# A change to a kernel

A Trainium2 kernel in Tile. Each change is traced through the code before it is run; then its result is given, and at the end why.

## The inputs

From the reference program:

~~~python
D_MODEL = 1024
BATCH = 1
SEQ = 512
DEPTH = 1
ATTN_HEADS = 8
KV_HEADS = 2
HEAD_DIM = 64
GQA_GROUP = ATTN_HEADS // KV_HEADS
ATTN_WIDTH = ATTN_HEADS * HEAD_DIM
KV_WIDTH = KV_HEADS * HEAD_DIM
WINDOW = 128
ATTN_BLOCK = 128
ROPE_DIM = HEAD_DIM // 4
ROPE_THETA = 500000.0
RNN_WIDTH = D_MODEL // 2
RNN_HEADS = 8
RNN_HEAD_DIM = RNN_WIDTH // RNN_HEADS
CONV_WIDTH = 4
LRU_C = 8.0
MIX_WIDTH = ATTN_WIDTH + RNN_WIDTH
IN_WIDTH = ATTN_WIDTH + 2 * KV_WIDTH + 2 * RNN_WIDTH
PEER_HEADS = 8
PEER_N_KEYS = 128
PEER_N_EXPERTS = PEER_N_KEYS * PEER_N_KEYS
PEER_HALF_DIM = 128
PEER_TOPK = 16
PEER_CHUNK = 128
ALPHA = (2.0 * DEPTH) ** 0.25
BETA = (8.0 * DEPTH) ** -0.25
EPS = 1e-5
kernel_name = "hymba_hawk_swa_sink_peer_deepnorm"
_first_inputs = setup_inputs
_narrow_inputs = setup_inputs
~~~

The reference program's inputs, by name, type and shape:

~~~text
x: float32 [1, 512, 1024]
w_in: float32 [1024, 1792]
b_in: float32 [1792]
attn_sinks: float32 [8]
conv_w: float32 [4, 512]
conv_b: float32 [512]
gate_a_w: float32 [8, 64, 64]
gate_a_b: float32 [512]
gate_x_w: float32 [8, 64, 64]
gate_x_b: float32 [512]
lru_lambda: float32 [512]
norm_attn_g: float32 [512]
norm_rnn_g: float32 [512]
w_out: float32 [1024, 1024]
b_out: float32 [1024]
ln1_g: float32 [1024]
ln1_b: float32 [1024]
peer_w_q: float32 [1024, 2048]
peer_keys_1: float32 [128, 128]
peer_keys_2: float32 [128, 128]
peer_u: float32 [16384, 1024]
peer_v: float32 [16384, 1024]
ln2_g: float32 [1024]
ln2_b: float32 [1024]
~~~

## The kernel

This version passes the check below.

~~~python
import math
from contextlib import ExitStack
import numpy as np
import concourse.bass as bass
import concourse.tile as tile
from concourse import mybir
F32 = mybir.dt.float32
F16 = mybir.dt.float16
BF16 = mybir.dt.bfloat16
I32 = mybir.dt.int32
U32 = mybir.dt.uint32
AF = mybir.ActivationFunctionType
OP = mybir.AluOpType
AX = mybir.AxisListType.X
P = 128
S = 512
D = 1024
NT = 4
DC = 8
HEADS = 8
TOPK = 16
NKEY = 128
NEXP = NKEY * NKEY
ALPHA = 2.0 ** 0.25
EPS = 1e-5
WS = 64.0
GS = 16.0
NEG = -1e30
NG = 1
NL = 5
ND = NT - NG
NTOK = ND * P
TCH = 16
XT = NT - 1
X = 32
XG = P // X
UT = NTOK - X
NCH = UT // TCH
XCH = X // TCH
NQ = 2
EG = 8
NW = 64
UT_BUFS = 1
U_HEAD = 10
U_HEAD2 = 16
Q_POOL = 0.75
OLA = 4
X0 = 4
XN = 1
RES = 2
U_POOL = 0.0
U_ALT_END = 64
K2_BUFS = 8
RAW_BUFS = 4
W_BUFS = 3
GR_BUFS = 3
C_U = 2.0
C_N = 0.87
PRE = 10
T2_BUFS = 18
ROWN = [16, 8, 5, 4, 3, 2, 2, 2] + [1] * 8
ROWO = [sum(ROWN[:i]) for i in range(TOPK)]
NCAND = sum(ROWN)
HH = HEADS // 2
YH = 6
UTP = 0
LKP = 0
UV = 2
C_CONVW, C_CONVB, C_GAB, C_GXB, C_LAM, C_NA, C_NR, C_BZ, C_L1G, C_L1B = \
    0, 16, 20, 24, 28, 32, 36, 40, 48, 56
NCOL = 64
R_QKV, R_SINK, R_BOUT, R_L1G, R_L1B, R_L2G, R_L2B = 0, 768, 776, 1800, 2824, 3848, 4872
NROW = 5896
def layout(inp):
    g = {k: np.asarray(v) for k, v in inp.items()}
    f = np.float32
    c = np.ascontiguousarray
    x = g["x"][0]
    w_in = g["w_in"]
    b_in = g["b_in"]
    qperm = np.array([(kv * 4 + gg) * 64 + d for gg in range(4) for kv in range(2) for d in range(64)])
    cols = np.concatenate([qperm, np.arange(512, 1792)])
    def blocks(w):
        n = w.shape[1] // P
        return c(w.reshape(DC, P, n, P).transpose(2, 1, 0, 3))
    def col(v):
        return v.reshape(-1, P).T
    rows = np.concatenate([qperm, np.arange(512, 1024)])
    ga = np.zeros((4, P, P), f)
    gx = np.zeros((4, P, P), f)
    for h in range(8):
        r = (h % 2) * 64
        ga[h // 2, r:r + 64, r:r + 64] = g["gate_a_w"][h]
        gx[h // 2, r:r + 64, r:r + 64] = g["gate_x_w"][h]
    colpack = np.concatenate([
        g["conv_w"].reshape(4, 4, P).transpose(2, 1, 0).reshape(P, 16),
        col(g["conv_b"]), col(g["gate_a_b"]), col(g["gate_x_b"]), col(g["lru_lambda"]),
        col(g["norm_attn_g"][qperm]), col(g["norm_rnn_g"]), col(b_in[768:]),
        col(g["ln1_g"]), col(g["ln1_b"])], axis=1)
    rowpack = np.concatenate([b_in[cols][:768], g["attn_sinks"], g["b_out"], g["ln1_g"], g["ln1_b"],
                              g["ln2_g"], g["ln2_b"]])
    pos = np.arange(S, dtype=f)
    inv = (f(500000.0) ** (-np.arange(0, 16, 2, dtype=f) / f(16))).astype(f)
    ang = (pos[:, None] * inv[None, :]).astype(f)
    rot = np.stack([np.cos(ang), np.sin(ang)], axis=1).astype(f)
    tabs = np.array([ROWO, [0] + ROWN[:-1], list(range(TOPK))], f)
    qi = np.arange(P)[:, None]
    ki = np.arange(2 * P)[None, :]
    diff = P + qi - ki
    mask = np.where((diff >= 0) & (diff < 128), 0.0, NEG).astype(f)
    u = g["peer_u"]
    v = g["peer_v"]
    return {
        "xT": c(x.T.reshape(DC, P, S).transpose(1, 0, 2)),
        "x": c(x),
        "w_in": blocks(w_in[:, cols]),
        "w_out": c(g["w_out"][rows].reshape(DC, P, D)),
        "w_q": blocks(g["peer_w_q"]),
        "keys": c(np.stack([g["peer_keys_1"].T, g["peer_keys_2"].T], axis=1)),
        "gates": c(np.concatenate([ga, gx]).transpose(1, 0, 2)),
        "cols": c(colpack),
        "rows": c(rowpack),
        "uT": c(u.reshape(NKEY, P, DC, P).transpose(0, 3, 2, 1)),
        "u": c(u),
        "v": c(v),
        "rot": c(rot.reshape(NT, P, 16).transpose(1, 0, 2)),
        "mask": mask,
        "ident": np.eye(P, dtype=f),
        "tabs": c(np.broadcast_to(np.repeat(tabs.reshape(-1), TOPK)[None], (P, 3 * TOPK * TOPK))),
        "iota": c(np.broadcast_to(np.repeat(np.arange(P), 4).astype(f)[None], (P, 4 * P))),
    }
def program(tc, nc, a, out, dbg=None, stop=None):
    ctx = ExitStack()
    with ctx:
        _program(ctx, tc, nc, a, out, dbg or {}, stop)
def _program(ctx, tc, nc, a, out, dbg, stop):
    V, A, G, T = nc.vector, nc.scalar, nc.gpsimd, nc.tensor
    cp = ctx.enter_context(tc.tile_pool(name="cp", bufs=1))
    ps = ctx.enter_context(tc.tile_pool(name="ps", bufs=1, space=bass.MemoryType.PSUM))
    dr = ctx.enter_context(tc.tile_pool(name="dr", bufs=1, space=bass.MemoryType.DRAM))
    PB = {"u": 2, "v": 6}
    TORDER = list(range(NG, NT)) + list(range(NG))
    uid = [0]
    def mk(pool, shape, dt, tag, bufs):
        uid[0] += 1
        return pool.tile(shape, dt, name=f"{tag}_{uid[0]}", tag=tag, bufs=bufs)
    def bank(tag="v"):
        return mk(ps, [P, 512], F32, "ps" + tag, PB[tag])
    def const(shape, dt, name):
        return mk(cp, shape, dt, name, 1)
    def rowb(off, n):
        t = a["rows"]
        return bass.AP(tensor=t.tensor, offset=t.offset + off, ap=[[0, P], [1, n]])
    def dump(name, ap):
        if name in dbg:
            nc.sync.dma_start(dbg[name], ap)
    cols = const([P, NCOL], F32, "cols")
    ident = const([P, P], F32, "ident")
    keys = const([P, 2, P], F32, "keys")
    hh = const([P, DC, S], F16, "hh")
    hl = const([P, DC, S], F16, "hl")
    ahd = [mk(dr, [P, D], F32, f"ahd{t}", 1) for t in range(NT)]
    ah = {}
    ones = const([P, 1], F32, "ones")
    V.memset(ones, 1.0)
    def col(i):
        return cols[:, i:i + 1]
    def split(raw, hi, lo, pool=False):
        if pool:
            A.activation(raw, raw, AF.Copy, scale=WS)
            A.activation(hi, raw, AF.Copy)
            G.tensor_tensor(lo, raw, hi, op=OP.subtract)
        else:
            A.activation(hi, raw, AF.Copy, scale=WS)
            V.scalar_tensor_tensor(lo, raw, WS, hi, op0=OP.mult, op1=OP.subtract)
    def mm3(o, lh, ll, rh, rl, c, first, last):
        T.matmul(o, lh, rh, start=first, stop=False)
        T.matmul(o, lh, rl, start=False, stop=False)
        T.matmul(o, ll, rh, start=False, stop=last)
    def rsqrt(pool, v, tag):
        n = v.shape[1]
        y = mk(pool, [P, n], F32, tag + "y", 2)
        w = mk(pool, [P, n], F32, tag + "w", 2)
        hv = mk(pool, [P, n], F32, tag + "h", 2)
        V.tensor_scalar(w.bitcast(I32), v.bitcast(I32), 1, None, op0=OP.arith_shift_right)
        V.tensor_scalar(y.bitcast(I32), w.bitcast(I32), -1.0, float(0x5f3759df), op0=OP.mult, op1=OP.add)
        V.tensor_scalar(hv, v, -0.5, None, op0=OP.mult)
        for _ in range(3):
            V.tensor_tensor(w, y, y, op=OP.mult)
            V.tensor_tensor(w, w, hv, op=OP.mult)
            V.scalar_tensor_tensor(y, w, 1.5, y, op0=OP.add, op1=OP.mult)
        return y
    def layer_stats(pool, src, tag):
        st = mk(pool, [P, 2, 6], F32, tag + "st", 2)
        for i in range(2):
            V.bn_stats(st[:, i], src[:, i * 512:(i + 1) * 512])
        mv = mk(pool, [P, 2], F32, tag + "mv", 2)
        V.bn_aggr(mv, st)
        ve = mk(pool, [P, 1], F32, tag + "ve", 2)
        V.tensor_scalar(ve, mv[:, 1:2], EPS, None, op0=OP.add)
        return mv, rsqrt(pool, ve, tag)
    rp = ctx.enter_context(tc.tile_pool(name="rp", bufs=1))
    def raw4():
        return mk(rp, [P, 1024], F32, "raw", RAW_BUFS)
    def whl():
        h_ = mk(rp, [P, DC, P], F16, "wh", W_BUFS)
        l_ = mk(rp, [P, DC, P], F16, "wl", W_BUFS)
        return h_, l_
    T0 = NG * P
    W = []
    nu = [0]
    nact = [0]
    ncol = [0]
    vdone = [0]
    def u_mm(cut=(0, UT)):
        b = nu[0]
        nu[0] += 1
        r = raw4().rearrange("p (c e) -> p c e", c=DC)
        nc.sync.dma_start(r, a["uT"][b])
        wh, wl = whl()
        with tc.high_priority():
            split(r, wh, wl, b < U_ALT_END and int((b + 1) * U_POOL) > int(b * U_POOL))
        o = bank("v" if UV and 2 <= b < NW - 4 and b % UV == 0 else "u")[:, :UT]
        for c0, c1 in zip(cut, cut[1:]):
            for c in range(DC):
                mm3(o[:, c0:c1], wh[:, c], wl[:, c], hh[:, c, T0 + c0:T0 + c1], hl[:, c, T0 + c0:T0 + c1], c,
                    c == 0, c == DC - 1)
        return b, o
    def u_act(b, o):
        w, n = W[0][:, b % NW], min(ncol[0], UT) if b < NW else 0
        if n:
            tmp = mk(gp, [P, UT], F32, "utmp", UT_BUFS)
            A.activation(tmp[:, :n], o[:, :n], AF.Gelu_apprx_tanh, scale=1.0 / WS)
            (G if UTP else V).tensor_tensor(w[:, :n], w[:, :n], tmp[:, :n], op=OP.mult)
        if n < UT:
            A.activation(w[:, n:], o[:, n:], AF.Gelu_apprx_tanh, scale=1.0 / WS)
        nact[0] = b + 1
    def u_block():
        if nu[0] < min(NKEY, NW + vdone[0]):
            u_act(*u_mm())
    mix = ExitStack()
    mp = mix.enter_context(tc.tile_pool(name="mp", bufs=1))
    gw = mk(mp, [P, 8, P], F32, "gw", 1)
    rowq = mk(mp, [P, 776], F32, "rowq", 1)
    rot = mk(mp, [P, NT, 16], F32, "rot", 1)
    maskf = mk(mp, [P, 256], F32, "maskf", 1)
    maskb = mk(mp, [P, 256], BF16, "maskb", 1)
    identb = mk(mp, [P, P], BF16, "identb", 1)
    xh = mk(mp, [P, DC, S], F16, "xh", 1)
    xl = mk(mp, [P, DC, S], F16, "xl", 1)
    mh = mk(mp, [P, DC, S], F16, "mh", 1)
    ml = mk(mp, [P, DC, S], F16, "ml", 1)
    def t2():
        return mk(mp, [P, S], F32, "t2", T2_BUFS)
    def wblock(i):
        r = raw4().rearrange("p (c e) -> p c e", c=DC)
        nc.sync.dma_start(r, a["w_in"][i])
        return r
    zw = {}
    def zprep(i):
        r = wblock(i)
        wh, wl = whl()
        split(r, wh, wl)
        zw[i] = wh, wl
    def zblock(i):
        wh, wl = zw.pop(i)
        o = bank()
        for c in range(DC):
            mm3(o, wh[:, c], wl[:, c], xh[:, c], xl[:, c], c, c == 0, c == DC - 1)
        return o
    def xchunk(i):
        r = t2()
        nc.sync.dma_start(r, a["xT"][:, i])
        A.activation(xh[:, i], r, AF.Copy)
        V.tensor_tensor(xl[:, i], r, xh[:, i], op=OP.subtract)
    r6 = raw4().rearrange("p (c e) -> p c e", c=DC)
    zw[6] = whl()
    for k in range(2):
        ks = slice(4 * k, 4 * k + 4)
        nc.sync.dma_start(r6[:, ks], a["w_in"][6, :, ks])
        split(r6[:, ks], zw[6][0][:, ks], zw[6][1][:, ks])
        for i in range(4 * k, 4 * k + 4):
            xchunk(i)
    nc.sync.dma_start(cols, a["cols"])
    zprep(7)
    nc.sync.dma_start(gw, a["gates"])
    lam = cols[:, C_LAM:C_LAM + 4]
    sm = [mk(mp, [P, 4], F32, f"sp{i}", 1) for i in range(5)]
    V.tensor_scalar(sm[0], lam, -1.0, None, op0=OP.mult)
    V.tensor_tensor(sm[1], sm[0], lam, op=OP.min)
    A.activation(sm[1], sm[1], AF.Exp)
    V.tensor_scalar(sm[2], sm[1], 2.0, None, op0=OP.add)
    V.reciprocal(sm[2], sm[2])
    V.tensor_tensor(sm[1], sm[1], sm[2], op=OP.mult)
    V.tensor_tensor(sm[2], sm[1], sm[1], op=OP.mult)
    V.tensor_scalar(sm[3], sm[2], 1.0 / 17, 1.0 / 15, op0=OP.mult, op1=OP.add)
    for k in (13, 11, 9, 7, 5, 3, 1):
        V.tensor_tensor(sm[3], sm[3], sm[2], op=OP.mult)
        V.tensor_scalar(sm[3], sm[3], 1.0 / k, None, op0=OP.add)
    V.tensor_tensor(sm[3], sm[3], sm[1], op=OP.mult)
    V.tensor_scalar(sm[4], sm[0], 0.0, 4.0, op0=OP.max, op1=OP.mult)
    cc = mk(mp, [P, 4], F32, "cc", 1)
    V.scalar_tensor_tensor(cc, sm[3], 8.0, sm[4], op0=OP.mult, op1=OP.add)
    cch = mk(mp, [P, 4], F32, "cch", 1)
    V.tensor_scalar(cch, cc, 0.5, None, op0=OP.mult)
    ccn = mk(mp, [P, 4], F32, "ccn", 1)
    V.tensor_scalar(ccn, cc, -1.0, None, op0=OP.mult)
    hb = mk(mp, [P, 8], F32, "hb", 1)
    V.tensor_scalar(hb, cols[:, C_GAB:C_GAB + 8], 0.5, None, op0=OP.mult)
    XC, REC, HREC = {}, {}, {}
    def conv(c, o):
        xp = mk(mp, [P, S + 4], F32, "xp", 2)
        G.memset(xp[:, 0:3], 0.0)
        A.activation(xp[:, 3:3 + S], o, AF.Identity, scale=1.0 / WS, bias=col(C_BZ + c))
        xc = t2()
        w0 = C_CONVW + 4 * c
        V.tensor_scalar(xc, xp[:, 0:S], col(w0), col(C_CONVB + c), op0=OP.mult, op1=OP.add)
        for j in range(1, 4):
            V.scalar_tensor_tensor(xc, xp[:, j:j + S], col(w0 + j), xc, op0=OP.mult, op1=OP.add)
        XC[c] = xc
    def rgates(c):
        xc = XC[c]
        pr = bank()
        T.matmul(pr, gw[:, c], xc, start=True, stop=True)
        pi = bank()
        T.matmul(pi, gw[:, 4 + c], xc, start=True, stop=True)
        tr = t2()
        A.activation(tr, pr, AF.Tanh, scale=0.5, bias=hb[:, c:c + 1])
        ti = t2()
        A.activation(ti, pi, AF.Tanh, scale=0.5, bias=hb[:, 4 + c:5 + c])
        th = t2()
        A.activation(th, tr, AF.Tanh, scale=cch[:, c:c + 1], bias=cch[:, c:c + 1])
        A.activation(tr, tr, AF.Exp, scale=ccn[:, c:c + 1], bias=ccn[:, c:c + 1])
        V.tensor_scalar(tr, tr, 1.0, None, op0=OP.add)
        q = t2()
        V.scalar_tensor_tensor(q, th, 1.0, tr, op0=OP.add, op1=OP.mult)
        V.scalar_tensor_tensor(tr, q, 4.0, tr, op0=OP.subtract, op1=OP.mult)
        V.scalar_tensor_tensor(ti, ti, 1.0, xc, op0=OP.add, op1=OP.mult)
        G.tensor_tensor(ti, ti, tr, op=OP.mult)
        A.activation(tr, tr, AF.Identity, scale=-0.5, bias=mone)
        REC[c] = th, ti, tr
    mone = mk(mp, [P, 1], F32, "mone", 1)
    V.memset(mone, -1.0)
    def recur(c):
        th, ti, ra = REC[c]
        A.activation(th, th, AF.Sqrt, scale=1.0 / 16)
        V.scalar_tensor_tensor(ti, ti, -1.0, th, op0=OP.mult, op1=OP.mult)
        V.tensor_tensor_scan(th, ra, ti, 0.0, op0=OP.mult, op1=OP.add)
        HREC[c] = th
    wqh = mk(mp, [P, DC, 1024], F16, "woh", 1)
    wql = mk(mp, [P, DC, 1024], F16, "wol", 1)
    qT = mk(mp, [P, 4, S], F32, "qT", 1)
    kT = mk(mp, [P, S], F32, "kT", 1)
    zv = [mk(mp, [P, 768], F32, "z", 4) for _ in range(NT)]
    def qk_prep(i):
        r = wblock(i)
        split(r, wqh[:, :, i * P:(i + 1) * P], wql[:, :, i * P:(i + 1) * P])
    def qkv(t):
        ts = slice(t * P, (t + 1) * P)
        o1 = bank()
        o2 = bank()
        for i, (o, sl) in enumerate(((o1, slice(0, 512)), (o2[:, :256], slice(512, 768)))):
            for c in range(DC):
                f, l = c == 0, c == DC - 1
                T.matmul(o, xh[:, c, ts], wqh[:, c, sl], start=f, stop=False)
                T.matmul(o, xh[:, c, ts], wql[:, c, sl], start=False, stop=False)
                T.matmul(o, xl[:, c, ts], wqh[:, c, sl], start=False, stop=l)
        z = zv[t]
        V.scalar_tensor_tensor(z[:, :512], o1, 1.0 / WS, rowq[:, :512], op0=OP.mult, op1=OP.add)
        V.scalar_tensor_tensor(z[:, 512:], o2[:, :256], 1.0 / WS, rowq[:, 512:768], op0=OP.mult, op1=OP.add)
        zz = z[:, :640].rearrange("p (h d) -> p h d", d=64)
        ta, tb = zz[:, :, 0:8], zz[:, :, 8:16]
        cb = rot[:, t, None, 0:8].to_broadcast([P, 10, 8])
        sb = rot[:, t, None, 8:16].to_broadcast([P, 10, 8])
        w = [mk(mp, [P, 10, 8], F32, f"rw{i}", 1) for i in range(4)]
        V.tensor_tensor(w[0], ta, cb, op=OP.mult)
        V.tensor_tensor(w[1], tb, sb, op=OP.mult)
        V.tensor_tensor(w[2], tb, cb, op=OP.mult)
        V.tensor_tensor(w[3], ta, sb, op=OP.mult)
        V.tensor_tensor(ta, w[0], w[1], op=OP.subtract)
        V.tensor_tensor(tb, w[2], w[3], op=OP.add)
    def qk_T(t):
        ts = slice(t * P, (t + 1) * P)
        z = zv[t]
        tq = bank()
        for g in range(4):
            T.transpose(tq[:, g * P:(g + 1) * P], z[:, g * P:(g + 1) * P], ident)
        tk = bank()
        T.transpose(tk[:, :P], z[:, 512:640], ident)
        A.activation(kT[:, ts], tk[:, :P], AF.Copy)
        A.activation(qT[:, :, ts], tq.rearrange("p (g t) -> p g t", g=4), AF.Copy)
    ssp = mk(ps, [P, 512], F32, "psu", PB["u"])
    PT, PP, LAST = {}, {}, {}
    def att_scores(b, kv):
        lo = 64 * kv
        nk = 2 if b else 1
        W = nk * P
        k0 = (b - 1) * P if b else 0
        per = 2 if b else 4
        sc = []
        for g0 in range(0, 4, per):
            o = bank()
            for g in range(g0, g0 + per):
                oo = o[:, (g - g0) * W:(g - g0 + 1) * W]
                T.matmul(oo, qT[lo:lo + 64, g, b * P:(b + 1) * P], kT[lo:lo + 64, k0:k0 + W],
                         start=True, stop=False)
                T.matmul(oo, identb, maskb[:, 256 - W:], start=False, stop=True)
            sc.append(o)
        m = mk(mp, [P, 4], F32, "am", 2)
        for i, o in enumerate(sc):
            V.tensor_reduce(m[:, i * per:(i + 1) * per], o.rearrange("p (g k) -> p g k", g=per), axis=AX, op=OP.max)
        sk = rowq[:, R_SINK + 4 * kv:R_SINK + 4 * kv + 4]
        V.scalar_tensor_tensor(m, m, 0.125, sk, op0=OP.mult, op1=OP.max)
        nm = mk(mp, [P, 4], F32, "anm", 2)
        V.tensor_scalar(nm, m, -1.0, None, op0=OP.mult)
        es = mk(mp, [P, 4], F32, "aes", 2)
        V.tensor_tensor(es, sk, m, op=OP.subtract)
        A.activation(es, es, AF.Exp)
        pp = [t2().rearrange("p (g k) -> p g k", g=2) for _ in range(2)]
        p = [pp[g // 2][:, g % 2] for g in range(4)]
        den = mk(mp, [P, 4], F32, "aden", 2)
        for g in range(4):
            aa = A.activation(p[g][:, :W], sc[g // per][:, (g % per) * W:(g % per + 1) * W], AF.Exp, scale=0.125,
                         bias=nm[:, g:g + 1], accum_out=den[:, g:g + 1])
        V.tensor_tensor(den, den, es, op=OP.add)
        V.reciprocal(den, den)
        for g in range(4):
            va = V.tensor_scalar(p[g][:, :W], p[g][:, :W], den[:, g:g + 1], None, op0=OP.mult)
        PP[b, kv] = p, nk
        LAST[b, kv] = aa.ins, va.ins
    def att_T(b, kv):
        p, nk = PP.pop((b, kv))
        pts = []
        for kb in range(nk):
            o = bank()
            for g in range(4):
                T.transpose(o[:, g * P:(g + 1) * P], p[g][:, kb * P:(kb + 1) * P], ident)
            pt = t2()
            if kb == 0:
                A.activation(pt, o, AF.Copy)
            else:
                V.tensor_copy(pt, o)
            pts.append(pt)
        PT[b, kv] = pts
    ssq = mk(mp, [P, NT, 2], F32, "ssq", 1)
    def att_out(b):
        po = bank()
        for kv in range(2):
            pts = PT.pop((b, kv))
            for i, pt in enumerate(pts):
                vb = b - len(pts) + 1 + i
                T.matmul(po[64 * kv:64 * kv + 64, :], zv[vb][:, 640 + 64 * kv:704 + 64 * kv], pt,
                         start=(i == 0), stop=(i == len(pts) - 1))
        oT = t2()
        A.activation(oT, po, AF.Copy)
        sq = t2()
        G.tensor_tensor(sq, oT, oT, op=OP.mult)
        og = t2().rearrange("p (g t) -> p g t", g=4)
        G.tensor_tensor(og, oT.rearrange("p (g t) -> p g t", g=4),
                        cols[:, C_NA:C_NA + 4, None].to_broadcast([P, 4, P]), op=OP.mult)
        s_ = slice(b * P, (b + 1) * P)
        A.activation(mh[:, 0:4, s_], og, AF.Copy)
        V.tensor_tensor(ml[:, 0:4, s_], og, mh[:, 0:4, s_], op=OP.subtract)
        return sq
    def att_ssq(b, sq):
        for g in range(4):
            T.matmul(ssp[:, 8 * b + g:8 * b + g + 1], sq[:, g * P:(g + 1) * P], ones, start=True, stop=True)
    def rnn_out(c, o):
        gl = t2()
        A.activation(gl, o, AF.Gelu_apprx_tanh, scale=1.0 / WS, bias=col(C_BZ + 4 + c))
        rn = t2()
        G.tensor_tensor(rn, HREC[c], gl, op=OP.mult)
        sq = t2()
        G.tensor_tensor(sq, rn, rn, op=OP.mult)
        V.tensor_scalar(mh[:, 4 + c], rn, col(C_NR + c), None, op0=OP.mult)
        V.scalar_tensor_tensor(ml[:, 4 + c], rn, col(C_NR + c), mh[:, 4 + c], op0=OP.mult, op1=OP.subtract)
        return sq
    def rnn_ssq(c, sq):
        for t in range(NT):
            T.matmul(ssp[:, 8 * t + 4 + c:8 * t + 5 + c], sq[:, t * P:(t + 1) * P], ones, start=True, stop=True)
    zc = {}
    zc[6] = zblock(6)
    conv(0, zc[6])
    nc.sync.dma_start(ident, a["ident"])
    nc.sync.dma_start(rowq, rowb(0, 776))
    nc.sync.dma_start(rot, a["rot"])
    nc.sync.dma_start(maskf, a["mask"])
    zprep(8)
    zc[7] = zblock(7)
    conv(1, zc[7])
    zprep(9)
    zc[8] = zblock(8)
    conv(2, zc[8])
    rgates(0)
    for i in range(6):
        qk_prep(i)
    zc[9] = zblock(9)
    conv(3, zc[9])
    rgates(1)
    V.tensor_copy(maskb, maskf)
    V.tensor_copy(identb, ident)
    qkv(0)
    rgates(2)
    qkv(1)
    qk_T(0)
    rgates(3)
    zprep(10)
    qkv(2)
    qk_T(1)
    for c in range(4):
        recur(c)
    att_scores(0, 0)
    att_scores(0, 1)
    qkv(3)
    qk_T(2)
    att_T(0, 0)
    att_scores(1, 0)
    att_T(0, 1)
    att_scores(1, 1)
    zc[10] = zblock(10)
    zprep(11)
    qk_T(3)
    s0 = att_out(0)
    att_T(1, 0)
    att_scores(2, 0)
    att_T(1, 1)
    att_ssq(0, s0)
    att_scores(2, 1)
    zc[11] = zblock(11)
    zprep(12)
    s1 = att_out(1)
    att_T(2, 0)
    att_scores(3, 0)
    att_T(2, 1)
    att_ssq(1, s1)
    att_scores(3, 1)
    zc[12] = zblock(12)
    zprep(13)
    s2 = att_out(2)
    att_T(3, 0)
    att_T(3, 1)
    zc[13] = zblock(13)
    att_ssq(2, s2)
    s3 = att_out(3)
    sqr = [rnn_out(c, zc[10 + c]) for c in range(4)]
    att_ssq(3, s3)
    for c in range(4):
        rnn_ssq(c, sqr[c])
    nc.sync.dma_start(keys, a["keys"])
    V.tensor_reduce(ssq.rearrange("p t k -> p (t k)"), ssp[:, :8 * NT].rearrange("p (a g) -> p a g", g=4), axis=AX,
                    op=OP.add)
    V.tensor_scalar(ssq, ssq, 1.0 / 512, EPS, op0=OP.mult, op1=OP.add)
    rs = rsqrt(mp, ssq.rearrange("p t k -> p (t k)"), "rms")
    V.tensor_scalar(rs, rs, 1.0 / WS, None, op0=OP.mult)
    dump("mh", mh)
    dump("rs", rs)
    woh = mk(mp, [P, DC, D], F16, "woh", 1)
    wol = mk(mp, [P, DC, D], F16, "wol", 1)
    bout = mk(mp, [P, D], F32, "bout", 1)
    nc.sync.dma_start(bout, rowb(R_BOUT, D))
    for c in range(DC):
        r = raw4()
        nc.sync.dma_start(r, a["w_out"][c])
        ia, iv = LAST[2 + c // 4, c // 2 % 2]
        with tc.issue_after(ia), tc.issue_after(iv):
            split(r, woh[:, c], wol[:, c])
    HAT = {}
    ag = mk(mp, [P, D], F32, "ag", 1)
    ab = mk(mp, [P, D], F32, "ab", 1)
    for r, off in ((ag, R_L1G), (ab, R_L1B)):
        nc.sync.dma_start(r, rowb(off, D))
        A.activation(r, r, AF.Copy, scale=ALPHA)
    XA = {}
    def proj(t, part):
        ts = slice(t * P, (t + 1) * P)
        if part == 0:
            XA[t] = raw4()
            nc.sync.dma_start(XA[t], a["x"][ts])
            A.activation(XA[t], XA[t], AF.Copy, scale=ALPHA)
            G.tensor_tensor(XA[t], XA[t], bout, op=OP.add)
        xa = XA[t]
        oo = [bank(), bank()]
        for hf in range(2):
            sl = slice(hf * 512, hf * 512 + 512)
            for c in range(4 * part, 4 * part + 4):
                f, l = c == 4 * part, c == 4 * part + 3
                T.matmul(oo[hf], mh[:, c, ts], woh[:, c, sl], start=f, stop=False)
                T.matmul(oo[hf], mh[:, c, ts], wol[:, c, sl], start=False, stop=False)
                T.matmul(oo[hf], ml[:, c, ts], woh[:, c, sl], start=False, stop=l)
        for hf in range(2):
            sl = slice(hf * 512, hf * 512 + 512)
            V.scalar_tensor_tensor(xa[:, sl], oo[hf], rs[:, 2 * t + part:2 * t + part + 1], xa[:, sl],
                                   op0=OP.mult, op1=OP.add)
        if part == 0:
            return
        mv, ri = layer_stats(mp, xa, "ln1")
        hat = mk(mp, [P, D], F32, "hat", 2)
        V.tensor_scalar(hat, xa, mv[:, 0:1], ri, op0=OP.subtract, op1=OP.mult)
        HAT[t] = hat
    def transposed(t):
        ts = slice(t * P, (t + 1) * P)
        for hf in range(2):
            o = bank()
            for c in range(4):
                T.transpose(o[:, c * P:(c + 1) * P], HAT[t][:, (4 * hf + c) * P:(4 * hf + c + 1) * P], ident)
            ht = t2().rearrange("p (c t) -> p c t", c=4)
            for c in range(4):
                cg = 4 * hf + c
                A.activation(ht[:, c], o[:, c * P:(c + 1) * P], AF.Identity, scale=col(C_L1G + cg),
                             bias=col(C_L1B + cg))
            hs = slice(4 * hf, 4 * hf + 4)
            A.activation(hh[:, hs, ts], ht, AF.Copy)
            V.tensor_tensor(hl[:, hs, ts], ht, hh[:, hs, ts], op=OP.subtract)
        hat = HAT[t]
        G.tensor_tensor(hat, hat, ag, op=OP.mult)
        G.tensor_tensor(hat, hat, ab, op=OP.add)
        nc.sync.dma_start(ahd[t], hat)
    ta, tb, tc_, td = TORDER
    proj(ta, 0)
    proj(ta, 1)
    proj(tb, 0)
    proj(tb, 1)
    proj(tc_, 0)
    transposed(ta)
    proj(tc_, 1)
    transposed(tb)
    proj(td, 0)
    proj(td, 1)
    transposed(tc_)
    head = [u_mm((0, 2 * P, UT)), u_mm()]
    transposed(td)
    mix.close()
    if stop == "mixer":
        return
    pp = ctx.enter_context(tc.tile_pool(name="pp", bufs=1))
    W.append(mk(pp, [P, NW, UT], F32, "act", 1))
    def gathered(table, idx):
        r = mk(pp, [P, D], F32, "gr", GR_BUFS)
        G.indirect_dma_start(out=r, out_offset=None, in_=table,
                             in_offset=bass.IndirectOffsetOnAxis(ap=idx, axis=0))
        return r
    gp_ctx = ExitStack()
    ga_ = gp_ctx.enter_context(tc.tile_pool(name="ga", bufs=1))
    gp = gp_ctx.enter_context(tc.tile_pool(name="gp", bufs=1))
    iota = mk(gp, [P, NKEY, 4], F16, "iota", 1)
    iof = raw4()
    nc.sync.dma_start(iof[:, :512], a["iota"])
    V.tensor_copy(iota, iof[:, :512].rearrange("p (k r) -> p k r", r=4))
    tabf = raw4()
    nc.sync.dma_start(tabf[:, :3 * TOPK * TOPK], a["tabs"])
    tabs = mk(ga_, [P, 3, 1, TOPK, TOPK], F16, "tabs", 1)
    V.tensor_copy(tabs, tabf[:, :3 * TOPK * TOPK].rearrange("p (a b r k) -> p a b r k", a=3, b=1, k=TOPK))
    VV = [mk(ga_, [P, HEADS, 2, TOPK], F32, f"vv{t}", 1) for t in range(NT)]
    II = [mk(ga_, [P, HEADS, 2, TOPK], U32, f"ii{t}", 1) for t in range(NT)]
    def top16(jobs, rest):
        ws = []
        for vals, idx, src in jobs:
            V.max(vals[:, 0:8], src)
        for vals, idx, src in jobs:
            V.max_index(idx[:, 0:8], vals[:, 0:8], src)
        for vals, idx, src in jobs:
            w = rest(len(ws), src)
            V.match_replace(w, vals[:, 0:8], src, NEG * 1e8)
            ws.append(w)
        for (vals, idx, src), w in zip(jobs, ws):
            V.max(vals[:, 8:16], w)
        for (vals, idx, src), w in zip(jobs, ws):
            V.max_index(idx[:, 8:16], vals[:, 8:16], w)
    QT = {}
    def query(i):
        r = raw4().rearrange("p (c e) -> p c e", c=DC)
        nc.sync.dma_start(r, a["w_q"][i])
        wh, wl = whl()
        split(r, wh, wl, int((i + 1) * Q_POOL) > int(i * Q_POOL))
        o = bank()
        for sl in (slice(T0, S), slice(0, T0)) if i == 0 else (slice(0, S),):
            for c in range(DC):
                mm3(o[:, sl], wh[:, c], wl[:, c], hh[:, c, sl], hl[:, c, sl], c, c == 0, c == DC - 1)
        qt = mk(gp, [P, S], F32, "k2", K2_BUFS)
        A.activation(qt, o, AF.Copy, scale=1.0 / WS)
        QT[i] = qt
    def scores(i):
        hd, side = divmod(i, 2)
        qt = QT.pop(i)
        o = bank()
        for t in range(NT):
            T.matmul(o[:, t * P:(t + 1) * P], qt[:, t * P:(t + 1) * P], keys[:, side], start=True, stop=True)
        sc = mk(gp, [P, NT, NKEY], F32, "k2", K2_BUFS)
        A.activation(sc, o.rearrange("p (t k) -> p t k", t=NT), AF.Copy)
        top16([(VV[t][:, hd, side], II[t][:, hd, side], sc[:, t]) for t in TORDER],
              lambda i, src, w=mk(gp, [P, NT, NKEY], F32, "k2", K2_BUFS): w[:, i])
    EI = {}
    GATE = {}
    EX = {}
    OH = {}
    first = {}
    def over(ap):
        return ap.to_broadcast([P, HH, TOPK, TOPK])
    def experts(t):
        sc = mk(ga_, [P, HEADS, TOPK], F32, "esc", 2)
        es = [mk(ga_, [P, HEADS, TOPK], F16, f"es{i}", 2) for i in range(2)]
        for h0 in range(0, HEADS, HH):
            hs = slice(h0, h0 + HH)
            vv = VV[t][:, hs]
            fi = mk(ga_, [P, HH, 2, TOPK], F16, "fi", 2)
            V.tensor_copy(fi, II[t][:, hs])
            d1 = mk(ga_, [P, HH, TOPK], F16, "d1", 2)
            V.tensor_copy(d1[:, :, 0:1], fi[:, :, 0, 0:1])
            V.tensor_tensor(d1[:, :, 1:], fi[:, :, 0, 1:], fi[:, :, 0, :TOPK - 1], op=OP.subtract)
            cand = mk(ga_, [P, HH, NCAND], F32, "cand", 2)
            for i in range(8):
                n = ROWN[i]
                V.tensor_tensor(cand[:, :, ROWO[i]:ROWO[i] + n], vv[:, :, 1, :n],
                                vv[:, :, 0, i:i + 1].to_broadcast([P, HH, n]), op=OP.add)
            V.tensor_tensor(cand[:, :, ROWO[8]:], vv[:, :, 0, 8:16],
                            vv[:, :, 1, 0:1].to_broadcast([P, HH, 8]), op=OP.add)
            pos = mk(ga_, [P, HH, TOPK], U32, "pos", 2)
            yield
            for h in range(0, HH, 2):
                top16([(sc[:, h0 + i], pos[:, i], cand[:, i]) for i in (h, h + 1)],
                  lambda i, src: mk(ga_, [P, NCAND], F32, "mr2", 2))
                yield
            pj = mk(ga_, [P, HH, TOPK], F16, "pj", 2)
            V.tensor_copy(pj, pos)
            ge = mk(ga_, [P, HH, TOPK, TOPK], F16, "ge", 1)
            pr = mk(ga_, [P, HH, TOPK, TOPK], F16, "pr", 1)
            def rowsum(dst):
                for n in (8, 4, 2):
                    V.tensor_tensor(pr[:, :, :n], pr[:, :, :n], pr[:, :, n:2 * n], op=OP.add)
                V.tensor_tensor(dst, pr[:, :, 0], pr[:, :, 1], op=OP.add)
            V.tensor_tensor(ge, over(pj[:, :, None, :]), over(tabs[:, 0]), op=OP.is_ge)
            E = G if LKP and t not in first else V
            E.tensor_tensor(pr, ge, over(d1[:, :, :, None]), op=OP.mult)
            rowsum(es[0][:, hs])
            yield
            V.tensor_tensor(pr, ge, over(tabs[:, 1]), op=OP.mult)
            rowsum(es[1][:, hs])
            V.tensor_tensor(pj, pj, es[1][:, hs], op=OP.subtract)
            yield
            V.tensor_tensor(ge, over(pj[:, :, None, :]), over(tabs[:, 2]), op=OP.is_equal)
            E.tensor_tensor(pr, ge, over(fi[:, :, 1, :, None]), op=OP.mult)
            rowsum(es[1][:, hs])
            yield
        m = mk(ga_, [P, HEADS], F32, "gm", 2)
        V.tensor_copy(m, sc[:, :, 0])
        V.tensor_tensor(sc, sc, m[:, :, None].to_broadcast([P, HEADS, TOPK]), op=OP.subtract)
        A.activation(sc, sc, AF.Exp)
        V.tensor_reduce(m, sc, axis=AX, op=OP.add)
        V.reciprocal(m, m)
        pool = gp if t >= NG else pp
        gate = mk(pool, [P, HEADS * TOPK], F32, f"gate{min(t, NG)}", 1 if t < NG else 2)
        V.tensor_tensor(gate.rearrange("p (h k) -> p h k", h=HEADS), sc,
                        m[:, :, None].to_broadcast([P, HEADS, TOPK]), op=OP.mult)
        if t < NG or t == XT:
            ei = mk(pool, [P, HEADS * TOPK], I32, "ei", 1)
            V.scalar_tensor_tensor(ei.rearrange("p (h k) -> p h k", h=HEADS), es[0], float(NKEY), es[1],
                                   op0=OP.mult, op1=OP.add)
            EI[t] = ei
        if t >= NG:
            ex = mk(ga_, [P, 2, P], F32, "ex", 2)
            for i in range(2):
                V.tensor_copy(ex[:, i], es[i].rearrange("p h k -> p (h k)"))
            EX[t] = ex[:, 0], ex[:, 1]
        GATE[t] = gate
        dump(f"gate{t}", gate)
    cut = [q * NCH // NQ for q in range(NQ + 1)]
    gscr = [mk(dr, [cut[q + 1] - cut[q], P, NKEY - NW, TCH], F32, f"gs{q}", 1) for q in range(NQ)]
    gscx = mk(dr, [XCH, P, NKEY, TCH], F32, "gsx", 1)
    def gate_cols(gh, gl, glf, src, c0, c1):
        gT = mk(gp, [P, P], F32, "gT", 1)
        V.tensor_scalar(gT[:, c0:c1], src, GS, None, op0=OP.mult)
        V.tensor_copy(gh[:, c0:c1], gT[:, c0:c1])
        V.tensor_tensor(glf[:, c0:c1], gT[:, c0:c1], gh[:, c0:c1], op=OP.subtract)
        V.tensor_copy(gl[:, c0:c1], glf[:, c0:c1])
    def gate_prep(t):
        o = bank()
        for k, src in enumerate((*EX[t], GATE[t])):
            T.transpose(o[:, k * P:(k + 1) * P], src, ident)
        eT = mk(gp, [P, 2, P], F16, "eT", 3)
        V.tensor_copy(eT, o[:, :2 * P].rearrange("p (k t) -> p k t", k=2))
        gh = mk(gp, [P, P], F16, "gh", 3)
        gl = mk(gp, [P, P], F16, "gl2", 3)
        n = P - X if t == XT else P
        glf = mk(gp, [P, P], F32, "glf", 3)
        gate_cols(gh, gl, glf, o[:, 2 * P:2 * P + n], 0, n)
        OH[t] = eT, gh, gl, glf
    XS = {}
    def x_prep():
        xi = mk(gp, [P, X], I32, "xi", 1)
        gx = mk(gp, [P, P], F32, "gx", 1)
        ahx = mk(gp, [P, D], F32, "ahx", 1)
        nc.sync.dma_start(gx[0:X], GATE[XT][P - X:P])
        for g in range(XG):
            gs = slice(g * X, (g + 1) * X)
            nc.sync.dma_start(xi[gs], EI[XT][P - X:P, gs])
            nc.sync.dma_start(ahx[gs], ahd[XT][P - X:P])
        XS.update(xi=xi, gx=gx, ahx=ahx, hx=mk(gp, [P, X], F32, "hx", 1), n=0)
    def x_gather(n):
        for j in range(XS["n"], min(X, n)):
            r = gathered(a["u"], XS["xi"][:, j:j + 1])
            V.scalar_tensor_tensor(r, r, 1.0 / ALPHA, XS["ahx"], op0=OP.mult, op1=OP.mult,
                                   accum_out=XS["hx"][:, j:j + 1])
            XS["n"] = j + 1
    def x_gates():
        hg = mk(gp, [P, P], F32, "hg", 1)
        for g in range(XG):
            gs = slice(g * X, (g + 1) * X)
            nc.sync.dma_start(hg[0:X, gs], XS["hx"][gs])
        gx = XS["gx"]
        A.activation(hg[0:X], hg[0:X], AF.Gelu_apprx_tanh)
        V.tensor_tensor(gx[0:X], gx[0:X], hg[0:X], op=OP.mult)
        o = bank()
        T.transpose(o[:, 0:X], gx[0:X], ident[0:X, 0:X])
        gate_cols(*OH[XT][1:], o[:, 0:X], P - X, P)
    NB = 8
    last = [None]
    sh = [P, NB // 4, NKEY, 4]
    def onehots(t, t0):
        eT, gh, gl, glf = OH[t]
        def tok(ap, g0=0):
            q = ap[:, t0 + 4 * g0:t0 + NB].rearrange("p (g r) -> p g r", r=4)[:, :, None, :]
            return q.to_broadcast([P, NB // 4 - g0, NKEY, 4])
        iob = iota[:, None].to_broadcast(sh)
        oa, ob, oh, ol = [mk(gp, sh, F16, "k2", K2_BUFS) for _ in range(4)]
        V.tensor_tensor(oa, iob, tok(eT[:, 0]), op=OP.is_equal)
        V.tensor_tensor(ob, iob, tok(eT[:, 1]), op=OP.is_equal)
        for i in range(OLA):
            q = (slice(None), i // 4, slice(None), i % 4)
            A.activation(ol[q], oa[q], AF.Copy, scale=glf[:, t0 + i:t0 + i + 1])
        last[0] = V.tensor_tensor(oh, oa, tok(gh), op=OP.mult)
        V.tensor_tensor(ol[:, OLA // 4:], oa[:, OLA // 4:], tok(gl, OLA // 4), op=OP.mult)
        return ob, oh, ol
    GST = {}
    def gate_mm(col0, ob, oh, ol):
        for g in range(NB // 4):
            c = col0 + 4 * g
            o = bank()
            for r in range(4):
                oo = o[:, r * P:(r + 1) * P]
                T.matmul(oo, ob[:, g, :, r], oh[:, g, :, r], start=True, stop=False)
                T.matmul(oo, ob[:, g, :, r], ol[:, g, :, r], start=False, stop=True)
            o = o.rearrange("p (r e) -> p r e", r=4)
            ch, q = divmod(c, TCH)
            if q == 0:
                GST[1] = mk(gp, [P, max(NW, NKEY - NW), TCH], F32, "gst", 2)
                if c >= UT:
                    GST[0] = mk(gp, [P, max(NW, NKEY - NW), TCH], F32, "gst", 2)
            def part(ap):
                return ap.rearrange("p e r -> p r e")
            A.activation(part(GST[1][:, :NKEY - NW, q:q + 4]), o[:, :, NW:], AF.Copy)
            if c < UT:
                na = min(nact[0], NW)
                wc = W[0][:, :, c:c + 4]
                V.tensor_tensor(part(wc[:, :na]), part(wc[:, :na]), o[:, :, :na], op=OP.mult)
                if na < NW:
                    A.activation(part(wc[:, na:]), o[:, :, na:NW], AF.Copy)
                ncol[0] = c + 4
            else:
                A.activation(part(GST[0][:, :NW, q:q + 4]), o[:, :, :NW], AF.Copy)
            if q == TCH - 4:
                if c < UT:
                    i = max(i for i in range(NQ) if cut[i] <= ch)
                    nc.sync.dma_start(gscr[i][ch - cut[i]], GST[1][:, :NKEY - NW])
                else:
                    nc.sync.dma_start(gscx[ch - NCH, :, :NW], GST[0][:, :NW])
                    nc.sync.dma_start(gscx[ch - NCH, :, NW:], GST[1][:, :NKEY - NW])
    def steps(gen, n):
        for _ in range(n):
            if next(gen, 1):
                return
    gact, gacc = {}, {}
    def gather_u(t, j):
        r = gathered(a["u"], EI[t][:, j:j + 1])
        V.scalar_tensor_tensor(r, r, 1.0 / ALPHA, ah[t], op0=OP.mult, op1=OP.mult, accum_out=gact[t][:, j:j + 1])
    def gather_v(t, j):
        if j == 0:
            A.activation(gact[t], gact[t], AF.Gelu_apprx_tanh)
            V.tensor_tensor(gact[t], gact[t], GATE[t], op=OP.mult)
        r = gathered(a["v"], EI[t][:, j:j + 1])
        if j == 0:
            V.tensor_scalar(gacc[t], r, gact[t][:, 0:1], None, op0=OP.mult)
        else:
            V.scalar_tensor_tensor(gacc[t], r, gact[t][:, j:j + 1], gacc[t], op0=OP.mult, op1=OP.add)
    def gathers(n0, n1):
        for n in range(n0, n1):
            t, j = divmod(n, 2 * P)
            if j < P:
                gather_u(t, j)
            else:
                gather_v(t, j - P)
    order = TORDER
    first.update({t: experts(t) for t in (XT, order[0])})
    for q in head:
        u_act(*q)
    for i in range(2 * HEADS):
        query(i)
        if i:
            scores(i - 1)
        if HEADS <= i < HEADS + YH:
            for t in first:
                next(first[t])
    scores(2 * HEADS - 1)
    for t, n in ((XT, U_HEAD), (order[0], U_HEAD2)):
        while not next(first[t], 1):
            if nu[0] < n:
                u_block()
        u_block()
        gate_prep(t)
        if t == XT:
            x_prep()
    u_block()
    SPT = P // NB
    NS = ND * SPT
    pend = onehots(order[0], 0)
    for s in range(NS):
        i, k = divmod(s, SPT)
        if k == 0:
            gen = experts((order[1], order[ND])[i]) if i < 2 else iter(())
        with tc.issue_after(last[0].ins):
            steps(gen, 99 if k == SPT - 2 else 1)
        if k == SPT - 1 and i == 0:
            gate_prep(order[1])
        if s == NS - X // NB - 2:
            x_gather(X)
            x_gates()
        nxt = onehots(order[(s + 1) // SPT], (s + 1) % SPT * NB) if s + 1 < NS else None
        x_gather((s - X0 + 1) * XN)
        if nu[0] < NW - RES:
            u_block()
        gate_mm(s * NB, *pend)
        pend = nxt
    while nu[0] < NW:
        u_block()
    gp_ctx.close()
    da = ctx.enter_context(tc.tile_pool(name="da", bufs=1))
    dp = ctx.enter_context(tc.tile_pool(name="dp", bufs=1))
    for t in range(NG):
        ah[t] = mk(dp, [P, D], F32, f"ah{t}", 1)
        nc.sync.dma_start(ah[t], ahd[t])
        gact[t] = mk(dp, [P, P], F32, f"gact{t}", 1)
        gacc[t] = mk(dp, [P, D], F32, f"gacc{t}", 1)
    acc = [[bank() for _ in range(2)] for _ in range(ND)]
    late = []
    def vblock(t, b, vh, vl, w_h, w_l, hfs=(0, 1)):
        f, l = b == 0, b == NKEY - 1
        tt = slice(t * P, (t + 1) * P)
        for vv in (vh, vl):
            for hf in hfs:
                T.matmul(acc[t][hf], w_h[:, tt], vv[:, hf * 512:hf * 512 + 512], start=f and vv is vh, stop=False)
        for hf in hfs:
            T.matmul(acc[t][hf], w_l[:, tt], vh[:, hf * 512:hf * 512 + 512], start=False, stop=l)
    gsb = None
    NU = nu[0]
    cost = [C_U] * (NKEY - NU) + [C_N] * NU
    run = 0.0
    tot = sum(cost) - 6.0
    pre = PRE * NG
    def gload(dst, e0, q):
        n = min(EG, NKEY - e0)
        nc.sync.dma_start(dst[:, cut[q]:cut[q + 1], :n],
                          gscr[q][:, :, e0 - NW:e0 - NW + n].rearrange("c p e t -> p c e t"))
    def xload(e0):
        r = mk(da, [P, XCH, EG, TCH], F32, "gxb", 2)
        nc.sync.dma_start(r, gscx[:, :, e0:e0 + EG].rearrange("c p e t -> p c e t"))
        return r
    gxn = xload(0)
    gsn = {}
    gathers(0, pre)
    gdone = pre
    for b in range(NKEY):
        while nu[0] <= b:
            u_block()
        w = W[0][:, b % NW]
        g, k = divmod(b - NW, EG)
        if k == 0 and g >= 0:
            gsb = gsn.pop(b)
        e0 = NW + (g + 1) * EG
        if NW <= e0 < NKEY and 1 <= k <= NQ:
            if k == 1:
                gsn[e0] = mk(da, [P, NCH, EG, TCH], F32, "gsb", 2)
            gload(gsn[e0], e0, k - 1)
        if b % EG == 0:
            gxb = gxn
        if b % EG == EG - 3 and b + EG < NKEY + EG - 3:
            gxn = xload(b - b % EG + EG)
        spare = nu[0] == NKEY and b % 2
        rv = raw4() if spare else mk(dp, [P, D], F32, "rv", 2)
        nc.sync.dma_start(rv, a["v"][b * P:(b + 1) * P])
        if spare:
            vh, vl = [q.rearrange("p c e -> p (c e)") for q in whl()]
        else:
            vh = mk(dp, [P, D], F16, "vh", 2)
            vl = mk(dp, [P, D], F16, "vl", 2)
        A.activation(vh, rv, AF.Copy)
        vs = V.tensor_tensor(vl, rv, vh, op=OP.subtract)
        if b >= NW:
            wc = w.rearrange("p (c t) -> p c t", t=TCH)
            V.tensor_tensor(wc, wc, gsb[:, :, k], op=OP.mult)
        w_h = mk(dp, [P, NTOK], F16, "w_h", NL)
        A.activation(w_h[:, :UT], w, AF.Copy)
        w_l = mk(dp, [P, NTOK], F16, "w_l", NL)
        V.tensor_tensor(w_l[:, :UT], w, w_h[:, :UT], op=OP.subtract)
        wx = [q[:, UT:].rearrange("p (c t) -> p c t", t=TCH) for q in (w_h, w_l)]
        A.activation(wx[0], gxb[:, :, b % EG], AF.Copy)
        V.tensor_tensor(wx[1], gxb[:, :, b % EG], wx[0], op=OP.subtract)
        vdone[0] = b + 1
        if b == NKEY - NL:
            l2g = mk(pp, [P, D], F32, "gr", GR_BUFS)
            nc.sync.dma_start(l2g, rowb(R_L2G, D))
            l2b = mk(pp, [P, D], F32, "gr", GR_BUFS)
            nc.sync.dma_start(l2b, rowb(R_L2B, D))
            res = {}
            for t in range(NG, NT):
                y = raw4()
                nc.sync.dma_start(y, ahd[t])
                res[t] = y
        if b < NKEY - NL:
            for t in range(ND):
                vblock(t, b, vh, vl, w_h, w_l)
        else:
            late.append((b, vh, vl, w_h, w_l))
        if b >= 1:
            u_block()
        run += cost[b]
        want = min(2 * P * NG, pre + math.ceil((2 * P * NG - pre) * run / tot))
        with tc.issue_after(vs.ins):
            gathers(gdone, want)
        gdone = want
    for t in range(ND - 1):
        for q in late:
            vblock(t, *q)
    for hf in range(2):
        for q in late:
            vblock(ND - 1, *q, hfs=(hf,))
    def finish(t):
        if t < NG:
            y = gacc[t]
            V.tensor_tensor(y, ah[t], gacc[t], op=OP.add)
        else:
            y = res[t]
            for hf in range(2):
                sl = slice(hf * 512, hf * 512 + 512)
                V.scalar_tensor_tensor(y[:, sl], acc[t - NG][hf], 1.0 / GS, y[:, sl], op0=OP.mult, op1=OP.add)
        mv, ri = layer_stats(pp, y, "ln2")
        if t == NT - 1:
            for hf in range(2):
                sl = slice(hf * 512, hf * 512 + 512)
                V.scalar_tensor_tensor(y[:, sl], y[:, sl], mv[:, 0:1], l2g[:, sl], op0=OP.subtract, op1=OP.mult)
                V.scalar_tensor_tensor(y[:, sl], y[:, sl], ri, l2b[:, sl], op0=OP.mult, op1=OP.add)
                (nc.sync, nc.scalar)[hf].dma_start(out[t * P:(t + 1) * P, sl], y[:, sl])
            return
        nm = mk(pp, [P, 1], F32, "ln2nm", 2)
        V.scalar_tensor_tensor(nm, mv[:, 0:1], -1.0, ri, op0=OP.mult, op1=OP.mult)
        A.activation(y, y, AF.Identity, scale=ri, bias=nm)
        V.tensor_tensor(y, y, l2g, op=OP.mult)
        G.tensor_tensor(y, y, l2b, op=OP.add)
        nc.sync.dma_start(out[t * P:(t + 1) * P], y)
    for t in range(NT):
        finish(t)
def kernel(**inputs):
    import concourse.bacc as _bacc
    from concourse.bass_utils import run_bass_kernel_spmd as _run
    arrays = layout(inputs)
    nc = _bacc.Bacc("TRN2", target_bir_lowering=False, num_devices=1)
    args = {k: nc.dram_tensor(k, v.shape, mybir.dt.from_np(v.dtype), kind="ExternalInput").ap()
            for k, v in arrays.items()}
    out = nc.dram_tensor("out", (S, D), F32, kind="ExternalOutput").ap()
    with tile.TileContext(nc, schedule_with_timeline_sim=True) as tc:
        program(tc, nc, args, out)
    r = _run(nc, [arrays], core_ids=[0])
    return r.results[0]["out"].reshape(1, S, D)
~~~

## The check

Each version is built for the chip and then run in the instruction-level simulator with its race detector on. The run must end, and the outputs must be finite and agree with the reference within bounds. A version can fail by a data race, a semaphore race, a deadlock, NaN or inf, wrong values, a read of memory that it has not written, or a refusal by the build. The simulator fills memory that was never written with NaN and refuses most reads of bytes that still belong to an earlier tile. Tile gives a tile its slot at its first write; tiles of one tag take their slots in the order in which the code first writes them, while other ready work may be reordered; a deadlock over slots is found when the kernel is built.

## Change 1, to the kernel above

~~~diff
--- before.py
+++ after.py
@@ -44,7 +44,6 @@
 U_HEAD = 10
 U_HEAD2 = 16
 Q_POOL = 0.75
-OLA = 4
 X0 = 4
 XN = 1
 RES = 2
@@ -64,7 +63,6 @@
 HH = HEADS // 2
 YH = 6
 UTP = 0
-LKP = 0
 UV = 2
 C_CONVW, C_CONVB, C_GAB, C_GXB, C_LAM, C_NA, C_NR, C_BZ, C_L1G, C_L1B = \
     0, 16, 20, 24, 28, 32, 36, 40, 48, 56
@@ -696,6 +694,10 @@
     first = {}
     def over(ap):
         return ap.to_broadcast([P, HH, TOPK, TOPK])
+    def spread(ap):
+        q = mk(ga_, [P, HH, TOPK, TOPK], F16, "bx", 1)
+        A.activation(q, over(ap), AF.Copy)
+        return q
     def experts(t):
         sc = mk(ga_, [P, HEADS, TOPK], F32, "esc", 2)
         es = [mk(ga_, [P, HEADS, TOPK], F16, f"es{i}", 2) for i in range(2)]
@@ -715,6 +717,7 @@
             V.tensor_tensor(cand[:, :, ROWO[8]:], vv[:, :, 0, 8:16],
                             vv[:, :, 1, 0:1].to_broadcast([P, HH, 8]), op=OP.add)
             pos = mk(ga_, [P, HH, TOPK], U32, "pos", 2)
+            bx = spread(d1[:, :, :, None])
             yield
             for h in range(0, HH, 2):
                 top16([(sc[:, h0 + i], pos[:, i], cand[:, i]) for i in (h, h + 1)],
@@ -729,16 +732,16 @@
                     V.tensor_tensor(pr[:, :, :n], pr[:, :, :n], pr[:, :, n:2 * n], op=OP.add)
                 V.tensor_tensor(dst, pr[:, :, 0], pr[:, :, 1], op=OP.add)
             V.tensor_tensor(ge, over(pj[:, :, None, :]), over(tabs[:, 0]), op=OP.is_ge)
-            E = G if LKP and t not in first else V
-            E.tensor_tensor(pr, ge, over(d1[:, :, :, None]), op=OP.mult)
+            V.tensor_tensor(pr, ge, bx, op=OP.mult)
             rowsum(es[0][:, hs])
+            bx = spread(fi[:, :, 1, :, None])
             yield
             V.tensor_tensor(pr, ge, over(tabs[:, 1]), op=OP.mult)
             rowsum(es[1][:, hs])
             V.tensor_tensor(pj, pj, es[1][:, hs], op=OP.subtract)
             yield
             V.tensor_tensor(ge, over(pj[:, :, None, :]), over(tabs[:, 2]), op=OP.is_equal)
-            E.tensor_tensor(pr, ge, over(fi[:, :, 1, :, None]), op=OP.mult)
+            V.tensor_tensor(pr, ge, bx, op=OP.mult)
             rowsum(es[1][:, hs])
             yield
         m = mk(ga_, [P, HEADS], F32, "gm", 2)
@@ -766,12 +769,11 @@
     cut = [q * NCH // NQ for q in range(NQ + 1)]
     gscr = [mk(dr, [cut[q + 1] - cut[q], P, NKEY - NW, TCH], F32, f"gs{q}", 1) for q in range(NQ)]
     gscx = mk(dr, [XCH, P, NKEY, TCH], F32, "gsx", 1)
-    def gate_cols(gh, gl, glf, src, c0, c1):
+    def gate_cols(gh, glf, src, c0, c1):
         gT = mk(gp, [P, P], F32, "gT", 1)
         V.tensor_scalar(gT[:, c0:c1], src, GS, None, op0=OP.mult)
         V.tensor_copy(gh[:, c0:c1], gT[:, c0:c1])
         V.tensor_tensor(glf[:, c0:c1], gT[:, c0:c1], gh[:, c0:c1], op=OP.subtract)
-        V.tensor_copy(gl[:, c0:c1], glf[:, c0:c1])
     def gate_prep(t):
         o = bank()
         for k, src in enumerate((*EX[t], GATE[t])):
@@ -779,11 +781,10 @@
         eT = mk(gp, [P, 2, P], F16, "eT", 3)
         V.tensor_copy(eT, o[:, :2 * P].rearrange("p (k t) -> p k t", k=2))
         gh = mk(gp, [P, P], F16, "gh", 3)
-        gl = mk(gp, [P, P], F16, "gl2", 3)
         n = P - X if t == XT else P
         glf = mk(gp, [P, P], F32, "glf", 3)
-        gate_cols(gh, gl, glf, o[:, 2 * P:2 * P + n], 0, n)
-        OH[t] = eT, gh, gl, glf
+        gate_cols(gh, glf, o[:, 2 * P:2 * P + n], 0, n)
+        OH[t] = eT, gh, glf
     XS = {}
     def x_prep():
         xi = mk(gp, [P, X], I32, "xi", 1)
@@ -816,19 +817,17 @@
     last = [None]
     sh = [P, NB // 4, NKEY, 4]
     def onehots(t, t0):
-        eT, gh, gl, glf = OH[t]
-        def tok(ap, g0=0):
-            q = ap[:, t0 + 4 * g0:t0 + NB].rearrange("p (g r) -> p g r", r=4)[:, :, None, :]
-            return q.to_broadcast([P, NB // 4 - g0, NKEY, 4])
+        eT, gh, glf = OH[t]
+        def tok(ap):
+            return ap[:, t0:t0 + NB].rearrange("p (g r) -> p g r", r=4)[:, :, None, :].to_broadcast(sh)
         iob = iota[:, None].to_broadcast(sh)
         oa, ob, oh, ol = [mk(gp, sh, F16, "k2", K2_BUFS) for _ in range(4)]
         V.tensor_tensor(oa, iob, tok(eT[:, 0]), op=OP.is_equal)
         V.tensor_tensor(ob, iob, tok(eT[:, 1]), op=OP.is_equal)
-        for i in range(OLA):
+        for i in range(NB):
             q = (slice(None), i // 4, slice(None), i % 4)
             A.activation(ol[q], oa[q], AF.Copy, scale=glf[:, t0 + i:t0 + i + 1])
         last[0] = V.tensor_tensor(oh, oa, tok(gh), op=OP.mult)
-        V.tensor_tensor(ol[:, OLA // 4:], oa[:, OLA // 4:], tok(gl, OLA // 4), op=OP.mult)
         return ob, oh, ol
     GST = {}
     def gate_mm(col0, ob, oh, ol):
@@ -917,7 +916,7 @@
         if k == 0:
             gen = experts((order[1], order[ND])[i]) if i < 2 else iter(())
         with tc.issue_after(last[0].ins):
-            steps(gen, 99 if k == SPT - 2 else 1)
+            steps(gen, 99 if k == SPT - 4 else 2 if k < 4 else 1)
         if k == SPT - 1 and i == 0:
             gate_prep(order[1])
         if s == NS - X // NB - 2:
~~~

### Trace

1. The diff, hunk by hunk.
- Constants `OLA` and `LKP` go.
- `spread` is new: tag `"bx"` in `ga_`, `[P, 4, 16, 16]` F16, 2048 bytes, `bufs` 1, written by a ScalarE copy of a broadcast.
- `experts`: `bx = spread(d1[:, :, :, None])` before the first yield of each half; the first multiply reads it; `bx = spread(fi[:, :, 1, :, None])` before the fourth yield; the last multiply reads that. `E` goes.
- `gate_cols`, `gate_prep`: tag `"gl2"` goes; `OH[t]` has three members.
- `onehots`: `ol` is filled by eight ScalarE copies instead of four plus a VectorE multiply.
- `steps` counts change to 99 at `k == 12`, 2 for `k < 4`, else 1.

2. Names. `OLA` was read only in `onehots`, `LKP` only in the line that set `E`, and both uses are gone. `gate_cols(*OH[XT][1:], o[:, 0:X], P - X, P)` now unpacks `gh, glf`, then source and two bounds: five arguments for `gate_cols(gh, glf, src, c0, c1)`. It matches.

3. Operands of `spread`. `d1[:, :, :, None]` is `[P, 4, 16, 1]`, and `fi[:, :, 1, :, None]` is `[P, 4, 16, 1]` too; `over` widens the last dim to 16. Partition plus three free dims, both sides in SBUF, on ScalarE. Values: `fi` holds indices below 128 and `d1` differences of magnitude below 128, both exact in F16. `d1` is completely written (column 0 by the copy, 1 to 15 by the subtract) before `spread`. Legal, and the same products as before.

4. `ol`. Indices 0..7 map to `(i // 4, i % 4)`, so groups 0 and 1 with r 0..3 each: all of `[P, 2, 128, 4]` is written. The scale is `glf[:, t0+i:t0+i+1]`, an F32 `[P, 1]`. The product is a 0/1 one-hot times the F32 residue, rounded to F16 at output, the same rounding that `gl` had. For XT, columns 96..127 of `glf` are written by `x_gates` at `s == NS - 6` = 42, before `onehots` for s+1 = 43. Tokens 96 to 127 begin at step 32+12 = 44. Closed.

5. `steps`. Each half of `experts` has 6 yields (one after `cand`, two in the `h` loop, three after), 12 in all. With k = 0..3 at two steps, 8 are done; k = 4..7 brings 12; k = 8 runs the tail. `gate_prep(order[1])` at k = 15 of i = 0 finds `EX[2]`. For i = 1 the generator is tile 0, also finished by k = 8. Closed.

6. Space, as the sum is near the limit. Per partition:
- `cp`: 256 + 512 + 1024 + 8192 + 8192 + 32 = 18208.
- `rp`: 16384 + 6144 + 6144 = 28672.
- `pp`: `act` 64·352·4 = 90112; `gr` 12288; gate and `ei` of tile 0, 1024; `ln2` small tiles 512: 103936.
- `ga_` before: `tabs` 1536, `vv` 4096, `ii` 4096, `esc` 1024, `es` 1024, `fi` 512, `d1` 256, `cand` 1600, `pos` 512, `mr2` 448, `pj` 256, `ge` 2048, `pr` 2048, `gm` 64, `ex` 2048 = 21568; with `bx` 23616.
- `gp` now: `iota` 1024, `k2` 16384, `utmp` 1408, gates 1024, `ei` 512, `gT` 512, `eT` 1536, `gh` 768, `glf` 1536, `xi` 128, `gx` 512, `ahx` 4096, `hx` 128, `hg` 512, `gst` 8192 = 38272.
The total is 212704. The Trainium skill's SBUF page gives about 208 KiB usable, 212992 bytes. The version fits only narrowly, with padding taken as 32 bytes.

7. Slots of `bx`. `first` holds generators for tile 3 (XT) and then tile 1. The query loop runs `next` on both for i = 8..13, six rounds, tile 3 first. Does one slot suffice when two generators are in flight?
- Round 1: tile 3 writes bx#1 (its `d1`), then tile 1 writes bx#2 (its `d1`).
- Rounds 2 and 3: `top16`, no `bx`.
- Round 4, tile 3: allocates and writes ge#1, multiplies with bx#1, then writes bx#3 (its `fi`).
- Round 4, tile 1: writes ge#2, multiplies with bx#2, then writes bx#4.
- Round 6, tile 3: `V.tensor_tensor(ge, over(pj[:, :, None, :]), over(tabs[:, 2]), op=OP.is_equal)` rewrites ge#1, and `V.tensor_tensor(pr, ge, bx, op=OP.mult)` reads ge#1 and bx#3.

8. Would bx#2 waiting for bx#1 be a fault by itself? The last reader of bx#1 is tile 3's multiply of round 4. It needs `pos`, `pj`, ge#1 and pr#1 of tile 3; `pos`, `fi`, `d1`, `cand` have two slots. None of these waits on bx#2, and other ready work may move ahead of the blocked copy. So bx#1 is released and bx#2 gets the slot. That alone closes.

9. bx#3. Tag order makes its first write follow bx#2's, and its slot comes free only after bx#2's last reader, tile 1's first multiply. That multiply reads ge#2. `ge = mk(ga_, [P, HH, TOPK, TOPK], F16, "ge", 1)` also has one slot, and ge#1 comes first in code order. ge#2 therefore waits for ge#1's last access, tile 3's last multiply in round 6. That multiply reads bx#3. The circle is:
bx#3 write → needs bx#2 released → tile 1's first multiply → needs ge#2 written → needs ge#1 released → tile 3's last multiply → needs bx#3.
`pr`, also with one slot, gives the same circle.

10. Can reordering break it? Tile 3's last multiply has a true data dependence on bx#3. Tile 1's first multiply has one on ge#2. The two remaining links are slot orders of tags `bx` and `ge`, fixed by first-write order. Before the change the wait on `ge` was harmless, because tile 3's steps from ge#1's first write to its release needed nothing of tile 1's; `bx` adds that need. No priority escapes it.

11. Elsewhere: generators for tiles 2 and 0 run one at a time in the main loop, where bx alternates write and read with no interleaving. `k2` use is four tiles per `onehots` as before, with ob, oh, ol of the pending set alive, so at most 7 or 8 of 8 slots. No further circle there.

12. Weighing. Arithmetic, names, shapes and space hold, the last narrowly. The slot circle between `bx` and `ge` in the interleaved rounds is certain on every schedule, and is met when the build allocates slots, before any simulation. The forecast is a deadlock found by the build.

Verdict before the run: it deadlocks (chance of passing: 4 in 100).

### Result

The version deadlocked.

~~~text
DeadlockException: Deadlock detected!
Tile ge_495_2782 (needed by I-2784, InstTensorTensor from kernel.py::734) is waiting for a slot of tag 'ge' of pool 'ga' (bufs=1); all of that tag's slots are held by ge_491_2770.
Tile bx_493_2778 (needed by I-2779, InstActivation from kernel.py::699) is waiting for a slot of tag 'bx' of pool 'ga' (bufs=1); all of that tag's slots are held by bx_457_2532.
Tile fi_533_3091 (needed by I-3092, InstTensorCopy from kernel.py::708) is waiting for a slot of tag 'fi' of pool 'ga' (bufs=2); all of that tag's slots are held by fi_445_2495, fi_453_2516.
Tile pj_608_3557 (needed by I-3558, InstTensorCopy from kernel.py::727) is waiting for a slot of tag 'pj' of pool 'ga' (bufs=2); all of that tag's slots are held by pj_494_2780, pj_554_3229.
Tile wh_628_3690 (needed by I-3692, InstActivation from kernel.py::172) is waiting for a slot of tag 'wh' of pool 'rp' (bufs=3); all of that tag's slots are held by wh_599_3483, wh_613_3571, wh_621_3647.
Tile raw_686_4010 (needed by I-4011, InstDMACopy from kernel.py::217) is waiting for a slot of tag 'raw' of pool 'rp' (bufs=4); all of that tag's slots are held by raw_627_3688, raw_636_3732, raw_658_3827, raw_675_3923.
If the tiles on a line above must be live at the same time, raise bufs= for their tag or give some of them another tag.
  line 1067, in kernel: with tile.TileContext(nc, schedule_with_timeline_sim=True) as tc:
~~~

## Trying a fix

Step 9 found this circle: ge_495 is tile 1's and waits on tile 3's ge_491; bx_493 is tile 3's `fi` spread and waits on tile 1's bx_457. Spreading `fi` into `pr`, already held, removes that request without the 2048 bytes of a second `bx` slot.

~~~diff
--- before.py
+++ after.py
@@ -735,12 +735,12 @@
             V.tensor_tensor(pr, ge, bx, op=OP.mult)
             rowsum(es[0][:, hs])
-            bx = spread(fi[:, :, 1, :, None])
             yield
             V.tensor_tensor(pr, ge, over(tabs[:, 1]), op=OP.mult)
             rowsum(es[1][:, hs])
             V.tensor_tensor(pj, pj, es[1][:, hs], op=OP.subtract)
+            A.activation(pr, over(fi[:, :, 1, :, None]), AF.Copy)
             yield
             V.tensor_tensor(ge, over(pj[:, :, None, :]), over(tabs[:, 2]), op=OP.is_equal)
-            V.tensor_tensor(pr, ge, bx, op=OP.mult)
+            V.tensor_tensor(pr, ge, pr, op=OP.mult)
             rowsum(es[1][:, hs])
             yield
~~~

Tile 3 now finishes its first half without a new `bx` slot, so `ge` and `pr` reach tile 1, which frees its own `bx`. The copy follows the last read of `pr` by `rowsum(es[1][:, hs])`; the product then overwrites its own input element by element, with exact F16 indices. The total stays at 212704 bytes of about 208 KiB, so the narrow fit is the main risk, with a hidden second slot fault behind it. Chance of passing: 88 in 100.

The patched version passed the check.

The run confirms that the slots of `ge` and `bx` now close, and that the build, the race detector and the values accept the `fi` spread held in `pr`; the patched version was not run on a chip. The patch cures the fault. It gives up that spread's early start: the copy now waits for `rowsum(es[1][:, hs])` to finish with `pr`. A second `bx` slot was another place, given 2048 bytes.

## Why change 1 failed

The deciding rule comes from the check's text and the message: one tag's slots are given in the code order of first writes, and held until the old tile's last access.

In the passing kernel the one-slot `ge` and `pr` stood in the same interleaving. The multiplies read `d1` and `fi` directly, and those tags have two slots, one for each generator, so from round 4 on tile 3 could finish its first half without anything from tile 1.

On a chip. The build stops while the instructions are being ordered, so no program exists and nothing reaches a chip.

The trace in hindsight. Step 9 decided it, and the message shows both slot links. Step 8 is borne out too: tile 1's `d1` spread did get the slot, and the third `bx` tile was the one that stuck.

Recounted, these hold: six yields per half and twelve in all, `bx` of 2048 bytes, and the total of 212704 bytes, which rests on padding each tile to 32 bytes per partition. The failing run did not test values, those of `ol` included. The patched version keeps `bx`, the `d1` spread, the eight copies into `ol` and the same total, so its pass shows that these build, fit and give values within bounds.

To carry over. When a change adds a tag inside generators that are advanced alternately, list in code order, across the generators, the first writes of every tag that has fewer slots than they may hold tiles at once. Where a tile outlives a yield, follow what its release waits for through the other generator, and check that the chain never leads back to a tile still waiting for that slot.
